# A change to a kernel

A Trainium2 kernel in Tile. Each change is traced through the code before it is run; then its result is given, and at the end why.

## The reference

~~~python
import math
import jax, jax.numpy as jnp
from jax import lax
import numpy as np
D_MODEL = 2048
BATCH = 1
SEQ = 512
DEPTH = 1
CONV_WIDTH = D_MODEL // 2
ATTN_WIDTH = D_MODEL - CONV_WIDTH
DIFF_HEAD_DIM = 64
V_HEAD_DIM = 2 * DIFF_HEAD_DIM
N_DIFF_HEADS = ATTN_WIDTH // V_HEAD_DIM
CONV_KERNEL = 31
D_FF = -(-8 * D_MODEL // (3 * 256)) * 256
IN_WIDTH = 2 * CONV_WIDTH + 3 * ATTN_WIDTH
Q_BLOCK = 128
EPS = 1e-6
LN_EPS = 1e-5
kernel_name = "hymba_conformer_conv_diff_attn_swiglu"
def rmsnorm(x, g):
    xf = x.astype(jnp.float32)
    y = xf * lax.rsqrt(jnp.mean(xf * xf, axis=-1, keepdims=True) + EPS)
    return (y * g.astype(jnp.float32)).astype(x.dtype)
def conformer_conv(u, w_dw, b_dw, ln_g, ln_b):
    a, gate = jnp.split(u, 2, axis=-1)
    h = a * jax.nn.sigmoid(gate)
    h = jnp.pad(h, ((0, 0), (CONV_KERNEL - 1, 0), (0, 0)))
    h = lax.conv_general_dilated(
        h, w_dw[:, None, :], window_strides=(1,), padding='VALID',
        dimension_numbers=('NWC', 'WIO', 'NWC'),
        feature_group_count=CONV_WIDTH) + b_dw
    hf = h.astype(jnp.float32)
    mu = jnp.mean(hf, axis=-1, keepdims=True)
    var = jnp.mean(jnp.square(hf - mu), axis=-1, keepdims=True)
    hf = (hf - mu) * lax.rsqrt(var + LN_EPS) * ln_g.astype(jnp.float32) + ln_b.astype(jnp.float32)
    return jax.nn.silu(hf).astype(u.dtype)
def diff_attention(q, k, v, lam):
    seq = q.shape[1]
    scale = DIFF_HEAD_DIM ** -0.5
    outs = []
    for i in range(seq // Q_BLOCK):
        q0 = i * Q_BLOCK
        kend = q0 + Q_BLOCK
        qb = q[:, q0:kend]
        kb = k[:, :kend]
        vb = v[:, :kend]
        s = jnp.einsum('bqhcd,bkhcd->bhcqk', qb, kb).astype(jnp.float32) * scale
        qpos = q0 + jnp.arange(Q_BLOCK)[:, None]
        kpos = jnp.arange(kend)[None, :]
        s = jnp.where(kpos <= qpos, s, -jnp.inf)
        p = jax.nn.softmax(s, axis=-1)
        a = p[:, :, 0] - lam * p[:, :, 1]
        outs.append(jnp.einsum('bhqk,bkhd->bqhd', a.astype(v.dtype), vb))
    return jnp.concatenate(outs, axis=1)
def setup_inputs(seed: int = 0) -> dict:
    key = jax.random.key(seed)
    ks = jax.random.split(key, 20)
    f32 = jnp.float32
    nrm = lambda k, shape, s: jax.random.normal(k, shape, f32) * s
    return {
        "x": nrm(ks[0], (BATCH, SEQ, D_MODEL), 1.0),
        "norm1_g": 1.0 + nrm(ks[1], (DEPTH, D_MODEL), 0.02),
        "w_in": nrm(ks[2], (DEPTH, D_MODEL, IN_WIDTH), D_MODEL ** -0.5),
        "conv_w": nrm(ks[3], (DEPTH, CONV_KERNEL, CONV_WIDTH), CONV_KERNEL ** -0.5),
        "conv_b": nrm(ks[4], (DEPTH, CONV_WIDTH), 0.02),
        "conv_ln_g": 1.0 + nrm(ks[5], (DEPTH, CONV_WIDTH), 0.02),
        "conv_ln_b": nrm(ks[6], (DEPTH, CONV_WIDTH), 0.02),
        "lam_q1": nrm(ks[7], (DEPTH, DIFF_HEAD_DIM), 0.1),
        "lam_k1": nrm(ks[8], (DEPTH, DIFF_HEAD_DIM), 0.1),
        "lam_q2": nrm(ks[9], (DEPTH, DIFF_HEAD_DIM), 0.1),
        "lam_k2": nrm(ks[10], (DEPTH, DIFF_HEAD_DIM), 0.1),
        "subln_g": 1.0 + nrm(ks[11], (DEPTH, V_HEAD_DIM), 0.02),
        "w_out": nrm(ks[12], (DEPTH, D_MODEL, D_MODEL), D_MODEL ** -0.5),
        "norm2_g": 1.0 + nrm(ks[13], (DEPTH, D_MODEL), 0.02),
        "w_gate": nrm(ks[14], (DEPTH, D_MODEL, D_FF), D_MODEL ** -0.5),
        "w_up": nrm(ks[15], (DEPTH, D_MODEL, D_FF), D_MODEL ** -0.5),
        "w_down": nrm(ks[16], (DEPTH, D_FF, D_MODEL), D_FF ** -0.5),
        "final_g": 1.0 + nrm(ks[17], (D_MODEL,), 0.02),
    }
def reference(x, norm1_g, w_in, conv_w, conv_b, conv_ln_g, conv_ln_b,
              lam_q1, lam_k1, lam_q2, lam_k2, subln_g, w_out, norm2_g,
              w_gate, w_up, w_down, final_g):
    B, S, _ = x.shape
    c2 = 2 * CONV_WIDTH
    for l in range(DEPTH):
        lam_init = 0.8 - 0.6 * math.exp(-0.3 * l)
        h = rmsnorm(x, norm1_g[l])
        z = h @ w_in[l]
        u_conv = z[..., :c2]
        q = z[..., c2:c2 + ATTN_WIDTH].reshape(B, S, N_DIFF_HEADS, 2, DIFF_HEAD_DIM)
        k = z[..., c2 + ATTN_WIDTH:c2 + 2 * ATTN_WIDTH].reshape(B, S, N_DIFF_HEADS, 2, DIFF_HEAD_DIM)
        v = z[..., c2 + 2 * ATTN_WIDTH:].reshape(B, S, N_DIFF_HEADS, V_HEAD_DIM)
        conv_out = conformer_conv(u_conv, conv_w[l], conv_b[l], conv_ln_g[l], conv_ln_b[l])
        lam = (jnp.exp(jnp.sum(lam_q1[l].astype(jnp.float32) * lam_k1[l].astype(jnp.float32)))
               - jnp.exp(jnp.sum(lam_q2[l].astype(jnp.float32) * lam_k2[l].astype(jnp.float32)))
               + lam_init)
        o = diff_attention(q, k, v, lam)
        o = rmsnorm(o, subln_g[l]) * (1.0 - lam_init)
        attn_out = o.reshape(B, S, ATTN_WIDTH)
        mix = jnp.concatenate([conv_out, attn_out], axis=-1) @ w_out[l]
        x = x + mix
        h = rmsnorm(x, norm2_g[l])
        x = x + (jax.nn.silu(h @ w_gate[l]) * (h @ w_up[l])) @ w_down[l]
    return rmsnorm(x, final_g)
_first_inputs = setup_inputs
def setup_inputs(seed=0):
    import zlib
    import numpy as np
    out = dict(_first_inputs(seed))
    spreads = {}
    factors = {'norm1_g': 2.815,
     'conv_b': 3.78,
     'conv_ln_g': 5.96,
     'conv_ln_b': 6.963,
     'lam_k1': 3.034,
     'lam_q2': 7.799,
     'lam_k2': 8.0,
     'subln_g': 5.166,
     'norm2_g': 4.402,
     'final_g': 2.836}
    for name, (base, spread) in spreads.items():
        noise = np.random.default_rng([zlib.crc32(name.encode()), seed]).standard_normal(out[name].shape)
        drawn = base * np.exp(spread * noise) if base else spread * noise
        out[name] = __import__('jax').numpy.asarray(drawn.astype(out[name].dtype))
    for name, factor in factors.items():
        out[name] = (out[name] * factor).astype(out[name].dtype)
    return out
_narrow_inputs = setup_inputs
def setup_inputs(seed=0):
    out = dict(_narrow_inputs(seed))
    wider = {'conv_ln_g': 3.1,
     'lam_q1': 12.0,
     'lam_k1': 12.0,
     'lam_k2': 3.31,
     'subln_g': 3.07,
     'final_g': 3.18}
    for name, times in wider.items():
        mean = out[name].mean()
        out[name] = (mean + times * (out[name] - mean)).astype(out[name].dtype)
    return out
_drawn_inputs = setup_inputs
def setup_inputs(seed=0):
    import zlib
    import numpy as np
    out = dict(_drawn_inputs(seed))
    spreads = {}
    factors = {}
    for name, (base, spread) in spreads.items():
        noise = np.random.default_rng([zlib.crc32(name.encode()), seed]).standard_normal(out[name].shape)
        drawn = base * np.exp(spread * noise) if base else spread * noise
        out[name] = __import__('jax').numpy.asarray(drawn.astype(out[name].dtype))
    for name, factor in factors.items():
        out[name] = (out[name] * factor).astype(out[name].dtype)
    return out
~~~

## The kernel

This version passes the check below. Lines that stand in the diff are not repeated here, as marked.

~~~python
from collections import defaultdict, deque
from contextlib import ExitStack
import concourse.bass as bass
import concourse.tile as tile
from concourse import mybir
from concourse.masks import make_identity, make_causal_mask
from concourse._compat import with_exitstack
F32 = mybir.dt.float32
F32R = mybir.dt.float32r
BF16 = mybir.dt.bfloat16
I32 = mybir.dt.int32
AF = mybir.ActivationFunctionType
ALU = mybir.AluOpType
AX = mybir.AxisListType
P = 128
S = 512
TB = S // P
D = 2048
KT = D // P
CW = 1024
CT = CW // P
CK = 31
NH = 8
HD = 64
DFF = 5632
NPAIR = DFF // 256
EPS = 1e-6
# ... lines 28 to 38 stand in the diff
    regB = ctx.enter_context(tc.tile_pool(name="regB", bufs=1))
    wts = ctx.enter_context(tc.tile_pool(name="wts", bufs=1))
    small = ctx.enter_context(tc.tile_pool(name="small", bufs=2))
    ps = ctx.enter_context(tc.tile_pool(name="ps", bufs=1, space=bass.MemoryType.PSUM))
    def r32(ap):
        return ap.bitcast(F32)
    def mm_bank():
        return ps.tile([P, 512], F32, tag="mm", bufs=5, name="mm")
    def s_bank():
        return ps.tile([P, 512], F32, tag="s", bufs=2, name="s")
    def t_bank():
        return ps.tile([P, 512], F32, tag="t", bufs=1, name="t")
    def slotB(i, dt=F32):
        return regB.tile([P, 512], dt, tag=f"b{i}", name=f"b{i}")
    def slotA(i, dt=F32R):
        return regA.tile([P, 512], dt, tag=f"a{i}", name=f"a{i}")
    pp = const.tile([P, NPAR], F32, name="pp")
    nc.sync.dma_start(pp, par)
    ident = const.tile([P, P], F32, name="ident")
    make_identity(nc, ident)
    identb = const.tile([P, P], BF16, name="identb")
    make_identity(nc, identb)
    maskb = const.tile([P, P], BF16, name="maskb")
# ... lines 62 to 73 stand in the diff
        y0 = small.tile([P, n], I32, name=f"ny{n}", tag=f"ny{n}")
        nc.vector.tensor_scalar(y0, h, -1.0, float(0x5F3759DF), op0=ALU.mult, op1=ALU.add)
        cur = y0.bitcast(F32)
        for it in range(3):
            t = small.tile([P, n], F32, name=f"nt{n}", tag=f"nt{n}")
            nc.vector.scalar_tensor_tensor(t, cur, -0.5, cur, op0=ALU.mult, op1=ALU.mult)
            t2 = small.tile([P, n], F32, name=f"nu{n}", tag=f"nu{n}")
            nc.vector.tensor_tensor(t2, t, ms, op=ALU.mult)
            nxt = y if it == 2 else small.tile([P, n], F32, name=f"nz{n}", tag=f"nz{n}")
            nc.vector.scalar_tensor_tensor(nxt, t2, 1.5, cur, op0=ALU.add, op1=ALU.mult)
            cur = nxt
    def row_broadcast(dst, rt, diag):
        d3 = diag.rearrange("p (b t) -> p b t", b=TB)
        nc.vector.tensor_tensor(
            d3,
            ident.unsqueeze(1).to_broadcast([P, TB, P]),
            rt.unsqueeze(2).to_broadcast([P, TB, P]),
            op=ALU.mult,
        )
        b = t_bank()
        nc.tensor.matmul(b, lhsT=ones, rhs=diag, start=True, stop=True)
        nc.scalar.copy(dst, b)
    def rstd_from_colsums(ssum, ones_col, eps, rt):
        b = t_bank()
        for tb in range(TB):
            nc.tensor.matmul(
                b[:, tb : tb + 1], lhsT=ssum[:, tb * P : (tb + 1) * P], rhs=ones_col, start=True, stop=True
            )
# ... lines 102 to 107 stand in the diff
    def load(src):
        t = wts.tile([P, 1024], F32, tag="raw", bufs=3, name="raw")
        nc.sync.dma_start(t, src)
        return t
    def split_w(t):
        wh = wts.tile([P, 1024], F32R, tag="wh", bufs=3, name="wh")
# ... lines 114 to 127 stand in the diff
            for s in range(2):
                def run(wh, wl, kc=kc, s=s):
                    h3 = wh.rearrange("p (k c) -> p k c", k=4)
# ... lines 131 to 199 stand in the diff
        def post(accs):
            for i in range(2):
                ct = 2 * g + i
                av = slotB(36 + 2 * (g % 2) + i)
                gv = slotB(24 + i)
                nc.vector.tensor_tensor(av, accs[i], rB[0], op=ALU.mult)
                nc.vector.tensor_tensor(gv, accs[2 + i], rB[0], op=ALU.mult)
                nc.scalar.activation(gv, gv, AF.Sigmoid)
                nc.vector.tensor_tensor(av, av, gv, op=ALU.mult)
                cacc[ct] = slotB(ct)
                def tap(d, ct=ct, h=av):
                    j = CK - 1 - d
                    w = pp[:, C_CW + ct * CK + j : C_CW + ct * CK + j + 1]
                    c = cacc[ct]
                    if d == 0:
                        b = pp[:, C_CB + ct : C_CB + ct + 1]
                        nc.vector.tensor_scalar(c, h, w, b, op0=ALU.mult, op1=ALU.add)
                    else:
                        nc.vector.scalar_tensor_tensor(c[:, d:], h[:, : S - d], w, c[:, d:], op0=ALU.mult, op1=ALU.add)
# ... lines 219 to 261 stand in the diff
        nc.vector.scalar_tensor_tensor(cacc[ct], cacc[ct], g, lnr[0], op0=ALU.mult, op1=ALU.mult)
# ... lines 263 to 272 stand in the diff
        ex = small.tile([P, 2], F32, name="lex", tag="lex", bufs=1)
        nc.scalar.activation(ex, sm, AF.Exp)
        nc.vector.tensor_tensor(lam, ex[:, 0:1], ex[:, 1:2], op=ALU.subtract)
        nc.vector.tensor_scalar(lam, lam, LAM_INIT, None, op0=ALU.add)
    vt = {}
    attn = [None] * NH
    def v_post(half):
        def post(accs):
            for tb in range(TB):
                vt[half, tb] = slotB(16 + half * TB + tb)
                nc.scalar.activation(vt[half, tb], accs[tb], AF.Copy, scale=rt1[:, tb : tb + 1])
        return post
    qk = {}
    def qk_post(g):
        def post(accs):
            for i in range(2):
                for j in range(2):
                    t = slotB(24 + 4 * (g % 2) + 2 * j + i)
                    nc.vector.tensor_tensor(t, accs[2 * j + i], rB[0], op=ALU.mult)
                    qk[2 * g + i, j] = t
        return post
    class Head:
        pass
    heads = [Head() for _ in range(NH)]
    def scores(h, qb):
        H = heads[h]
        q, k = qk[h, 0], qk[h, 1]
        kend = (qb + 1) * P
        sb = []
        for c in range(2):
            b = s_bank()
            rows = slice(c * HD, (c + 1) * HD)
            nc.tensor.matmul(b[:, :kend], lhsT=q[rows, qb * P : kend], rhs=k[rows, :kend], start=True, stop=False)
            nc.tensor.matmul(b[:, qb * P : kend], lhsT=identb, rhs=maskb, start=False, stop=True)
            sb.append(b)
        scale = HD**-0.5
        p = []
        sums = small.tile([P, 2], F32, name="sums", tag="sums", bufs=3)
        for c in range(2):
            m = small.tile([P, 1], F32, name="m", tag="m", bufs=4)
            nc.vector.tensor_reduce(m, sb[c][:, :kend], axis=AX.X, op=ALU.max)
            nm = small.tile([P, 1], F32, name="nm", tag="nm", bufs=4)
            nc.vector.tensor_scalar(nm, m, -scale, None, op0=ALU.mult)
            t = slotB(32 + 2 * (qb % 2) + c)
            nc.scalar.activation(t[:, :kend], sb[c][:, :kend], AF.Exp, bias=nm, scale=scale, accum_out=sums[:, c : c + 1])
            p.append(t)
        rs = small.tile([P, 2], F32, name="rs", tag="rs", bufs=3)
        nc.vector.reciprocal(rs, sums)
        r2 = small.tile([P, 1], F32, name="r2", tag="r2", bufs=3)
        nc.vector.tensor_tensor(r2, rs[:, 1:2], lam, op=ALU.mult)
        nc.vector.tensor_scalar(p[1][:, :kend], p[1][:, :kend], r2, None, op0=ALU.mult)
        nc.vector.scalar_tensor_tensor(
            p[0][:, :kend], p[0][:, :kend], rs[:, 0:1], p[1][:, :kend], op0=ALU.mult, op1=ALU.subtract
        )
        H.a = getattr(H, "a", {})
        H.a[qb] = p[0]
    def transpose_a(h, qb):
        H = heads[h]
        b = t_bank()
        for kb in range(qb + 1):
            nc.tensor.transpose(b[:, kb * P : (kb + 1) * P], H.a[qb][:, kb * P : (kb + 1) * P], ident)
        aT = slotB(36 + qb % 2)
        nc.scalar.copy(aT[:, : (qb + 1) * P], b[:, : (qb + 1) * P])
        H.aT = getattr(H, "aT", {})
        H.aT[qb] = aT
    def attend(h, qb):
        H = heads[h]
        b = t_bank()
        half, col = divmod(h, 4)
        for kb in range(qb + 1):
            nc.tensor.matmul(
                b[:, :P],
                lhsT=H.aT[qb][:, kb * P : (kb + 1) * P],
                rhs=vt[half, kb][:, col * P : (col + 1) * P],
                start=kb == 0,
                stop=kb == qb,
            )
        if qb == 0:
# ... lines 351 to 358 stand in the diff
            rt = small.tile([P, TB], F32, name="rto", tag="rto")
            rsqrt_newton(rt, ms, TB)
            o3 = H.o.rearrange("p (b d) -> p b d", b=TB)
            nc.vector.tensor_tensor(o3, o3, rt.unsqueeze(2).to_broadcast([P, TB, P]), op=ALU.mult)
    def transpose_o(h):
        H = heads[h]
        b = t_bank()
        for qb in range(TB):
            nc.tensor.transpose(b[:, qb * P : (qb + 1) * P], H.o[:, qb * P : (qb + 1) * P], ident)
        attn[h] = slotB(8 + h)
        nc.vector.tensor_scalar(attn[h], b, pp[:, C_SG : C_SG + 1], 1.0 - LAM_INIT, op0=ALU.mult, op1=ALU.mult)
    def mix_split(kt):
        src = cacc[kt] if kt < CT else attn[kt - CT]
# ... lines 372 to 418 stand in the diff
        def post(accs):
            gs, us = [], []
            for i in range(2):
                g = slotA(24 + i, F32)
                u = slotA(26 + i, F32)
                nc.vector.tensor_tensor(g, accs[i], rB[1], op=ALU.mult)
                nc.vector.tensor_tensor(u, accs[2 + i], rB[1], op=ALU.mult)
                nc.scalar.activation(g, g, AF.Silu)
                gs.append(g)
                us.append(u)
            for i in range(2):
                nc.vector.tensor_tensor(us[i], us[i], gs[i], op=ALU.mult)
                hidh[slot + i] = slotA(slot + i)
                hidl[slot + i] = slotA(12 + slot + i)
                split(hidh[slot + i], hidl[slot + i], us[i])
# ... lines 434 to 446 stand in the diff
        per = 1 if g < 3 else 2
        for u in range(8):
            h, qb = 2 * g + u // TB, u % TB
            n = end + u // per
            at[n].append(lambda h=h, qb=qb: scores(h, qb))
            at[n + 1].append(lambda h=h, qb=qb: transpose_a(h, qb))
# ... lines 453 to 468 stand in the diff
                lambda kc, s, pr=pair0 + i: w_gu[s][pr, kc], h2h, h2l, gu_post(pair0 + i, 2 * i)
# ... lines 470 to 507 stand in the diff
        run(*halves[i])
        if post is not None:
            post()
        budget = 3.2
        while bg and budget > 0:
            c, f = bg.popleft()
# ... lines 514 to 554 stand in the diff
    x = f["x"][0]
    w_in = f["w_in"][0]
    def pairs(w):
        n = w.shape[1] // 256
        return w.reshape(4, 4, P, n, 256).transpose(3, 0, 2, 1, 4).reshape(n, 4, P, 1024)
    def blocks(w):
        n, m = w.shape[0] // 256, w.shape[1] // 512
        return w.reshape(n, 2, P, m, 512).transpose(3, 0, 2, 1, 4).reshape(m, n, P, 1024)
    conv = np.stack([pairs(w_in[:, :CW]), pairs(w_in[:, CW : 2 * CW])], axis=2)
    qk = np.stack([pairs(w_in[:, 2 * CW : 3 * CW]), pairs(w_in[:, 3 * CW : 4 * CW])], axis=2)
    col = lambda v: v.reshape(-1, P).T
# ... lines 566 to 579 stand in the diff
        "w_out": blocks(f["w_out"][0]),
        "w_gate": pairs(f["w_gate"][0]),
        "w_up": pairs(f["w_up"][0]),
# ... lines 583 to 589 stand in the diff
    import concourse.bacc as _bacc
    import concourse.tile as _tile
    from concourse import mybir as _mybir
    from concourse.bass_utils import run_bass_kernel_spmd as _run
    nc = _bacc.Bacc("TRN2", target_bir_lowering=False, num_devices=1)
    arrays = _layout(inputs)
    ap = {
# ... lines 597 to 607 stand in the diff
~~~

## The check

Each version is built for the chip and then run in the instruction-level simulator with its race detector on. The run must end, and the outputs must be finite and agree with the reference within bounds. A version can fail by a data race, a semaphore race, a deadlock, NaN or inf, wrong values, a read of memory that it has not written, or a refusal by the build. The simulator fills memory that was never written with NaN and refuses most reads of bytes that still belong to an earlier tile. Tile gives a tile its slot at its first write; tiles of one tag take their slots in the order in which the code first writes them, while other ready work may be reordered; a deadlock over slots is found when the kernel is built.

## Change 1, to the kernel above

~~~diff
--- before.py
+++ after.py
@@ -28,11 +28,12 @@
 LN_EPS = 1e-5
 LAM_INIT = 0.8 - 0.6
 NEG = -1e30
-FF_BLOCKS = [6, 5, 5, 5, 1]
-C_G1, C_G2, C_CB, C_LG, C_LB, C_SG, C_CW = 0, 16, 32, 40, 48, 56, 57
+FF_BLOCKS = [5, 5, 5, 5, 2]
+MIX0 = 80
+C_G1, C_G2, C_GF, C_CB, C_LG, C_LB, C_SG, C_CW = 0, 16, 32, 48, 56, 64, 72, 73
 NPAR = C_CW + CT * CK
 @with_exitstack
-def decoder_layer(ctx: ExitStack, tc, x, xT, w_in, w_out, w_gu, w_dn, par, lamv, final_g, out):
+def decoder_layer(ctx: ExitStack, tc, xT, w_in, w_out, w_gu, w_dn, par, lamv, out):
     nc = tc.nc
     const = ctx.enter_context(tc.tile_pool(name="const", bufs=1))
     regA = ctx.enter_context(tc.tile_pool(name="regA", bufs=1))
@@ -62,12 +63,20 @@
     make_causal_mask(nc, maskb, mask_val=NEG)
     ones = const.tile([P, P], F32, name="ones")
     nc.vector.memset(ones, 1.0)
-    ones_cw = const.tile([P, P], F32, name="ones_cw")
+    ones_cw = const.tile([P, 1], F32, name="ones_cw")
     nc.vector.memset(ones_cw, 1.0 / CW)
+    warm = const.tile([P, 1], F32, name="warm")
+    nc.scalar.activation(warm, ones[:, :1], AF.Square)
+    eps_t = const.tile([P, 1], F32, name="eps_t")
+    nc.vector.memset(eps_t, EPS)
     ones_d = const.tile([P, 1], F32, name="ones_d")
     nc.vector.memset(ones_d, 1.0 / D)
     rB = [const.tile([P, S], F32, name=f"rB{i}", tag="rB") for i in range(1)] + [None]
     rt1 = const.tile([P, TB], F32, name="rt1")
+    def sq_tile():
+        return wts.tile([P, S], F32, tag="sq", bufs=1, name="sq")
+    def sum_tile():
+        return wts.tile([P, S], F32, tag="sum", bufs=1, name="sum")
     def rsqrt_newton(y, ms, n):
         h = small.tile([P, n], I32, name=f"nh{n}", tag=f"nh{n}")
         nc.vector.tensor_scalar(h, ms.bitcast(I32), 1, None, op0=ALU.logical_shift_right)
@@ -102,6 +111,15 @@
         ms = small.tile([P, TB], F32, name="ms", tag="ms")
         nc.vector.tensor_scalar(ms, b[:, :TB], eps, None, op0=ALU.add)
         rsqrt_newton(rt, ms, TB)
+    def add_square(eng, acc, src):
+        if acc is None:
+            new = sum_tile()
+            nc.scalar.activation(new, src, AF.Square)
+            return new
+        sq = sq_tile()
+        nc.scalar.activation(sq, src, AF.Square)
+        eng.tensor_tensor(acc, acc, sq, op=ALU.add)
+        return acc
     def split(hi, lo, src):
         nc.scalar.copy(hi, src)
         nc.vector.tensor_tensor(lo, src, r32(hi), op=ALU.subtract)
@@ -114,14 +132,16 @@
         wl = wts.tile([P, 1024], F32R, tag="wl", bufs=3, name="wl")
         split(wh, wl, t)
         return wh, wl
-    def mm3(acc, ah, al, bh, bl, stationary, first, last):
-        if stationary == "a":
-            nc.tensor.matmul(acc, lhsT=ah, rhs=bh, start=first, stop=False)
-            nc.tensor.matmul(acc, lhsT=ah, rhs=bl, start=False, stop=False)
-            nc.tensor.matmul(acc, lhsT=al, rhs=bh, start=False, stop=last)
+    def mm3(acc, ah, al, bh, bl, first, last):
+        nc.tensor.matmul(acc, lhsT=ah, rhs=bh, start=first, stop=False)
+        nc.tensor.matmul(acc, lhsT=ah, rhs=bl, start=False, stop=False)
+        nc.tensor.matmul(acc, lhsT=al, rhs=bh, start=False, stop=last)
     steps = []
     at = defaultdict(list)
     bg = deque()
+    now = [0]
+    def later(n, f):
+        at[now[0] + n].append(f)
     def feature_group(src, hi, lo, post):
         accs = []
         for kc in range(4):
@@ -131,69 +151,64 @@
                     l3 = wl.rearrange("p (k c) -> p k c", k=4)
                     if kc == 0:
                         accs.extend([mm_bank(), mm_bank()])
-                    for c in range(2):
-                        for k in range(4):
-                            kt = kc * 4 + k
-                            mm3(
-                                accs[s * 2 + c],
-                                h3[:, k, c * P : (c + 1) * P],
-                                l3[:, k, c * P : (c + 1) * P],
-                                hi[kt],
-                                lo[kt],
-                                "a",
-                                kt == 0,
-                                kt == KT - 1,
-                            )
+                    order = [(c, k) for c in range(2) for k in range(4)]
+                    if kc == 0:
+                        order.sort(key=lambda ck: ck[1])
+                    for c, k in order:
+                        kt = kc * 4 + k
+                        cut = slice(c * P, (c + 1) * P)
+                        mm3(
+                            accs[s * 2 + c], h3[:, k, cut], l3[:, k, cut], hi[kt], lo[kt], kt == 0, kt == KT - 1
+                        )
                 last = kc == 3 and s == 1
                 steps.append((src(kc, s), run, (lambda: post(accs)) if last else None))
-    def token_group(src, n, hi, lo, post):
+    def block_group(src, n, hi, lo, post, tokens):
         accs = []
         for kc in range(n):
             def run(wh, wl, kc=kc):
                 h3 = wh.rearrange("p (k c) -> p k c", k=2)
                 l3 = wl.rearrange("p (k c) -> p k c", k=2)
                 if kc == 0:
-                    accs.extend(mm_bank() for _ in range(TB))
-                for tb in range(TB):
+                    accs.extend(mm_bank() for _ in range(4))
+                for i in range(4):
+                    cut = slice(i * P, (i + 1) * P)
                     for k in range(2):
                         kt = kc * 2 + k
-                        mm3(
-                            accs[tb],
-                            hi[kt][:, tb * P : (tb + 1) * P],
-                            lo[kt][:, tb * P : (tb + 1) * P],
-                            h3[:, k],
-                            l3[:, k],
-                            "a",
-                            kt == 0,
-                            kt == 2 * n - 1,
-                        )
+                        if tokens:
+                            ops = hi[kt][:, cut], lo[kt][:, cut], h3[:, k], l3[:, k]
+                        else:
+                            ops = h3[:, k, cut], l3[:, k, cut], hi[kt], lo[kt]
+                        mm3(accs[i], *ops, kt == 0, kt == 2 * n - 1)
             steps.append((src(kc), run, (lambda: post(accs)) if kc == n - 1 else None))
     xh = [None] * KT
     xl = [None] * KT
     mixh = [None] * KT
     mixl = [None] * KT
     ssum1 = [None]
-    def load_xT(c):
-        t = load(xT[c])
-        for k in range(2):
-            kt = 2 * c + k
-            src = t[:, k * S : (k + 1) * S]
-            g = pp[:, C_G1 + kt : C_G1 + kt + 1]
-            xh[kt] = slotA(kt)
-            xl[kt] = slotA(16 + kt)
-            nc.scalar.activation(xh[kt], src, AF.Copy, scale=g)
-            nc.vector.scalar_tensor_tensor(xl[kt], src, g, r32(xh[kt]), op0=ALU.mult, op1=ALU.subtract)
-            sq = slotB(40 + kt % 4)
-            nc.scalar.activation(sq, src, AF.Square)
-            if kt == 0:
-                ssum1[0] = sq
-            else:
-                new = slotB(44 + kt % 2)
-                nc.gpsimd.tensor_tensor(new, ssum1[0], sq, op=ALU.add)
-                ssum1[0] = new
+    b = t_bank()
+    for n in range(6):
+        nc.tensor.matmul(b[:, :P], lhsT=ones, rhs=ones, start=True, stop=True)
+    xraw = [None] * KT
+    def load_xT(kt):
+        xraw[kt] = slotB(kt)
+        nc.sync.dma_start(xraw[kt], xT[kt])
+    def split_xT(kt):
+        g = pp[:, C_G1 + kt : C_G1 + kt + 1]
+        xh[kt] = slotA(kt)
+        xl[kt] = slotA(16 + kt)
+        nc.scalar.activation(xh[kt], xraw[kt], AF.Copy, scale=g)
+        nc.vector.scalar_tensor_tensor(xl[kt], xraw[kt], g, r32(xh[kt]), op0=ALU.mult, op1=ALU.subtract)
+    def square_xT(kt):
+        t = xraw[kt]
+        nc.scalar.activation(t, t, AF.Square)
+        if kt == 1:
+            ssum1[0] = sum_tile()
+        if kt >= 1:
+            prev = xraw[0] if kt == 1 else ssum1[0]
+            nc.gpsimd.tensor_tensor(ssum1[0], prev, t, op=ALU.add)
     def finish_rms1():
         rstd_from_colsums(ssum1[0], ones_d, EPS, rt1)
-        row_broadcast(rB[0], rt1, slotB(46))
+        later(1, lambda: row_broadcast(rB[0], rt1, sq_tile()))
     cacc = [None] * CT
     csum = [None]
     def conv_post(g):
@@ -219,43 +234,38 @@
                 for j in range(CK):
                     bg.append((0.6, lambda j=j, tap=tap: tap(j)))
                 def add_sum(ct=ct):
-                    if ct == 0:
-                        csum[0] = cacc[0]
-                    else:
-                        new = slotB(44 + ct % 2)
-                        nc.gpsimd.tensor_tensor(new, csum[0], cacc[ct], op=ALU.add)
-                        csum[0] = new
+                    if ct == 1:
+                        csum[0] = sum_tile()
+                    if ct >= 1:
+                        prev = cacc[0] if ct == 1 else csum[0]
+                        nc.gpsimd.tensor_tensor(csum[0], prev, cacc[ct], op=ALU.add)
                 bg.append((0.0, add_sum))
             if g == 3:
-                bg.append((0.0, ln_mean))
+                bg.append((0.0, lambda: later(2, ln_mean)))
         return post
     lnm = [None]
     lnr = [None]
     def ln_mean():
         b = t_bank()
-        nc.tensor.matmul(b, lhsT=ones_cw, rhs=csum[0], start=True, stop=True)
+        nc.tensor.matmul(b, lhsT=ones, rhs=csum[0], start=True, stop=True)
         lnm[0] = slotB(46)
-        nc.scalar.copy(lnm[0], b)
+        nc.scalar.activation(lnm[0], b, AF.Copy, scale=1.0 / CW)
+        csum[0] = None
         for ct in range(CT):
             bg.append((0.6, lambda ct=ct: ln_center(ct)))
-        bg.append((1.5, ln_rstd))
+        bg.append((0.0, lambda: later(2, ln_rstd)))
+    def ln_center(ct):
+        nc.vector.tensor_tensor(cacc[ct], cacc[ct], lnm[0], op=ALU.subtract)
+        csum[0] = add_square(nc.gpsimd, csum[0], cacc[ct])
+    def ln_rstd():
+        rt = small.tile([P, TB], F32, name="rtln", tag="rtln")
+        rstd_from_colsums(csum[0], ones_cw, LN_EPS, rt)
+        later(1, lambda: ln_scale(rt))
+    def ln_scale(rt):
+        lnr[0] = slotB(47)
+        row_broadcast(lnr[0], rt, sq_tile())
         for ct in range(CT):
             bg.append((0.6, lambda ct=ct: ln_out(ct)))
-    def ln_center(ct):
-        nc.vector.tensor_tensor(cacc[ct], cacc[ct], lnm[0], op=ALU.subtract)
-        sq = slotB(40 + ct % 4)
-        nc.scalar.activation(sq, cacc[ct], AF.Square)
-        if ct == 0:
-            csum[0] = sq
-        else:
-            new = slotB(44 + ct % 2)
-            nc.gpsimd.tensor_tensor(new, csum[0], sq, op=ALU.add)
-            csum[0] = new
-    def ln_rstd():
-        rt = small.tile([P, TB], F32, name="rtln", tag="rtln")
-        rstd_from_colsums(csum[0], ones_cw[:, :1], LN_EPS, rt)
-        lnr[0] = slotB(47)
-        row_broadcast(lnr[0], rt, slotB(46))
     def ln_out(ct):
         g = pp[:, C_LG + ct : C_LG + ct + 1]
         b = pp[:, C_LB + ct : C_LB + ct + 1]
@@ -263,10 +273,10 @@
         nc.scalar.activation(cacc[ct], cacc[ct], AF.Silu, bias=b)
     lam = const.tile([P, 1], F32, name="lam")
     def compute_lam():
-        lv = small.tile([P, 4 * HD], F32, name="lv", tag="lv", bufs=1)
+        lv = slotB(30)[:, : 4 * HD]
         nc.sync.dma_start(lv, lamv.partition_broadcast(P))
         l4 = lv.rearrange("p (a b d) -> p a b d", a=2, b=2)
-        pr = small.tile([P, 2, HD], F32, name="lpr", tag="lpr", bufs=1)
+        pr = slotB(31)[:, : 2 * HD].rearrange("p (a d) -> p a d", a=2)
         nc.vector.tensor_tensor(pr, l4[:, :, 0], l4[:, :, 1], op=ALU.mult)
         sm = small.tile([P, 2], F32, name="lsm", tag="lsm", bufs=1)
         nc.vector.tensor_reduce(sm, pr, axis=AX.X, op=ALU.add)
@@ -351,8 +361,8 @@
             H.o = slotB(38 + h % 2)
             H.oss = small.tile([P, TB], F32, name="oss", tag="oss", bufs=2)
         nc.vector.tensor_copy(H.o[:, qb * P : (qb + 1) * P], b[:, :P])
-        junk = wts.tile([P, 512], F32, name="junk2", tag="junk", bufs=1)
-        nc.scalar.activation(junk[:, :P], b[:, :P], AF.Square, accum_out=H.oss[:, qb : qb + 1])
+        junk = wts.tile([P, P], F32, name="junk", tag="junk", bufs=1)
+        nc.scalar.activation(junk, b[:, :P], AF.Square, accum_out=H.oss[:, qb : qb + 1])
         if qb == TB - 1:
             ms = small.tile([P, TB], F32, name="ms", tag="ms")
             nc.vector.tensor_scalar(ms, H.oss, 1.0 / P, EPS, op0=ALU.mult, op1=ALU.add)
@@ -372,47 +382,37 @@
         mixh[kt] = slotA(kt)
         mixl[kt] = slotA(16 + kt)
         split(mixh[kt], mixl[kt], src)
-    xres = {}
-    ss2 = const.tile([P, TB, 4], F32, name="ss2")
+    xres = [None] * KT
+    ssum2 = [None]
     h2h = [None] * KT
     h2l = [None] * KT
     def load_xres(cb):
-        for tb in range(TB):
-            xres[tb, cb] = slotB(32 + (8 + 4 * cb + tb) % 16)
-            nc.sync.dma_start(xres[tb, cb], x[tb * P : (tb + 1) * P, cb * 512 : (cb + 1) * 512])
-    def wout_post(cb, base):
+        for f in range(4):
+            kt = cb * 4 + f
+            xres[kt] = slotB(32 + (8 + kt) % 16)
+            nc.sync.dma_start(xres[kt], xT[kt])
+    def wout_post(cb):
         def post(accs):
-            for tb in range(TB):
-                r = xres[tb, cb]
-                nc.vector.tensor_tensor(r, accs[tb], r, op=ALU.add)
-                junk = wts.tile([P, 512], F32, name="junk2", tag="junk", bufs=1)
-                nc.scalar.activation(junk, r, AF.Square, accum_out=ss2[:, tb, cb : cb + 1])
             for f in range(4):
-                at[base + f].append(lambda f=f: transpose_x2(cb, f))
+                kt = cb * 4 + f
+                r = xres[kt]
+                nc.vector.tensor_tensor(r, accs[f], r, op=ALU.add)
+                g = pp[:, C_G2 + kt : C_G2 + kt + 1]
+                h2h[kt] = slotB(kt, F32R)
+                h2l[kt] = slotB(16 + kt, F32R)
+                nc.scalar.activation(h2h[kt], r, AF.Copy, scale=g)
+                nc.vector.scalar_tensor_tensor(h2l[kt], r, g, r32(h2h[kt]), op0=ALU.mult, op1=ALU.subtract)
+                ssum2[0] = add_square(nc.vector, ssum2[0], r)
             if cb == 3:
-                at[base + 4].append(finish_rms2)
+                later(2, finish_rms2)
         return post
-    def transpose_x2(cb, f):
-        kt = cb * 4 + f
-        b = s_bank()
-        for tb in range(TB):
-            nc.tensor.transpose(b[:, tb * P : (tb + 1) * P], xres[tb, cb][:, f * P : (f + 1) * P], ident)
-        g = pp[:, C_G2 + kt : C_G2 + kt + 1]
-        h2h[kt] = slotB(kt, F32R)
-        h2l[kt] = slotB(16 + kt, F32R)
-        nc.scalar.activation(h2h[kt], b, AF.Copy, scale=g)
-        nc.vector.scalar_tensor_tensor(h2l[kt], b, g, r32(h2h[kt]), op0=ALU.mult, op1=ALU.subtract)
-    def rms_newton(rt, ss, n):
-        ms = small.tile([P, n], F32, name=f"msr{n}", tag=f"msr{n}")
-        nc.vector.tensor_scalar(ms, ss, 1.0 / D, EPS, op0=ALU.mult, op1=ALU.add)
-        rsqrt_newton(rt, ms, n)
     def finish_rms2():
-        s4 = small.tile([P, TB], F32, name="s4", tag="s4")
-        nc.vector.tensor_reduce(s4, ss2, axis=AX.X, op=ALU.add)
         rt = small.tile([P, TB], F32, name="rt2", tag="rt2")
-        rms_newton(rt, s4, TB)
+        rstd_from_colsums(ssum2[0], ones_d, EPS, rt)
+        later(1, lambda: rB2(rt))
+    def rB2(rt):
         rB[1] = const.tile([P, S], F32, name="rB1", tag="rB")
-        row_broadcast(rB[1], rt, slotA(24, F32))
+        row_broadcast(rB[1], rt, sq_tile())
     hidh = {}
     hidl = {}
     def gu_post(pair, slot):
@@ -434,13 +434,14 @@
         return post
     def dn_post(cb):
         def post(accs):
-            for tb in range(TB):
-                nc.vector.tensor_tensor(xres[tb, cb], accs[tb], xres[tb, cb], op=ALU.add)
+            for f in range(4):
+                r = xres[cb * 4 + f]
+                nc.vector.tensor_tensor(r, accs[f], r, op=ALU.add)
         return post
     for g in range(4):
         feature_group(lambda kc, s, g=g: w_in[0][g, kc, s], xh, xl, conv_post(g))
-    token_group(lambda kc: w_in[1][0, kc], 8, xh, xl, v_post(0))
-    token_group(lambda kc: w_in[1][1, kc], 8, xh, xl, v_post(1))
+    block_group(lambda kc: w_in[1][0, kc], 8, xh, xl, v_post(0), True)
+    block_group(lambda kc: w_in[1][1, kc], 8, xh, xl, v_post(1), True)
     for g in range(4):
         feature_group(lambda kc, s, g=g: w_in[2][g, kc, s], xh, xl, qk_post(g))
         end = len(steps)
@@ -453,16 +454,16 @@
             at[n + 2].append(lambda h=h, qb=qb: attend(h, qb))
             if qb == TB - 1:
                 at[n + 3].append(lambda h=h: transpose_o(h))
-                if h >= 6:
-                    at[n + 3].append(lambda h=h: mix_split(CT + h))
+                if h >= 4:
+                    at[max(n + 3, MIX0)].append(lambda h=h: mix_split(CT + h))
     n0 = len(steps)
-    for kt in range(KT - 2):
-        at[n0 - 2 + kt // 3].append(lambda kt=kt: mix_split(kt))
+    assert n0 == MIX0
+    for kt in range(CT + 4):
+        at[n0 - 6 + 2 * (kt // 4) + kt % 4 // 2].append(lambda kt=kt: mix_split(kt))
     for cb in range(4):
         at[n0 + 8 * cb].append(lambda cb=cb: load_xres(cb))
-        token_group(lambda kc, cb=cb: w_out[cb, kc], 8, mixh, mixl, wout_post(cb, n0 + 8 * cb + 8))
+        block_group(lambda kc, cb=cb: w_out[cb, kc], 8, mixh, mixl, wout_post(cb), False)
     pair0 = 0
-    tail_pairs = FF_BLOCKS[-1]
     for n_pairs in FF_BLOCKS:
         for i in range(n_pairs):
             feature_group(
@@ -470,38 +471,60 @@
             )
         if pair0 + n_pairs < NPAIR:
             for cb in range(4):
-                token_group(
-                    lambda kc, cb=cb, p0=pair0: w_dn[p0 + kc, cb], n_pairs, hidh, hidl, dn_post(cb)
+                block_group(
+                    lambda kc, cb=cb, p0=pair0: w_dn[p0 + kc, cb], n_pairs, hidh, hidl, dn_post(cb), False
                 )
         pair0 += n_pairs
     n_main = len(steps)
     LOAD_AHEAD, SPLIT_AHEAD = 3, 2
+    TAIL = FF_BLOCKS[-1]
     raws, halves = {}, {}
-    def ensure(i):
-        for j in range(len(raws), min(i + LOAD_AHEAD + 1, len(steps))):
-            raws[j] = load(steps[j][0])
-        for j in range(len(halves), min(i + SPLIT_AHEAD + 1, len(steps))):
-            halves[j] = split_w(raws[j])
-    for c in range(2):
-        load_xT(c)
-    raws[0] = load(steps[0][0])
-    halves[0] = split_w(raws[0])
-    for c in range(2, 4):
-        load_xT(c)
-    raws[1] = load(steps[1][0])
-    halves[1] = split_w(raws[1])
-    for c in range(4, 8):
-        load_xT(c)
+    srcs = [step[0] for step in steps]
+    srcs += [w_dn[NPAIR - TAIL + p, cb] for cb in range(4) for p in range(TAIL)]
+    def ensure(i, cut=True):
+        for j in range(len(raws), min(i + LOAD_AHEAD + 1, len(srcs))):
+            raws[j] = load(srcs[j])
+        if cut:
+            for j in range(len(halves), min(i + SPLIT_AHEAD + 1, len(srcs))):
+                halves[j] = split_w(raws[j])
+    for n in range(2):
+        load_xT(2 * n)
+        raw = wts.tile([P, 1024], F32, tag="raw", bufs=3, name="raw")
+        wh = wts.tile([P, 1024], F32R, tag="wh", bufs=3, name="wh")
+        wl = wts.tile([P, 1024], F32R, tag="wl", bufs=3, name="wl")
+        for half in range(2):
+            cut = slice(half * 512, (half + 1) * 512)
+            nc.sync.dma_start(raw[:, cut], steps[n][0][:, cut])
+            if half == 0:
+                load_xT(2 * n + 1)
+        raws[n], halves[n] = raw, (wh, wl)
+    for n in range(2):
+        wh, wl = halves[n]
+        for half in range(2):
+            cut = slice(half * 512, (half + 1) * 512)
+            if n == 0:
+                split_xT(2 * half)
+            split(wh[:, cut], wl[:, cut], raws[n][:, cut])
+            if n == 0:
+                split_xT(2 * half + 1)
+    for kt in range(4, 8):
+        load_xT(kt)
+        split_xT(kt)
+    raws[2] = load(steps[2][0])
+    for kt in range(8, 12):
+        load_xT(kt)
+    raws[3] = load(steps[3][0])
+    for kt in range(12, KT):
+        load_xT(kt)
+    at[1].append(lambda: [split_xT(kt) for kt in range(8, 12)])
+    at[2].append(lambda: [split_xT(kt) for kt in range(12, 16)])
+    for n in range(4):
+        at[1 + n].append(lambda n=n: [square_xT(kt) for kt in range(4 * n, 4 * n + 4)])
+    at[6].append(finish_rms1)
     compute_lam()
-    fg = []
     for i in range(n_main):
+        now[0] = i
         ensure(i)
-        if i == 4:
-            finish_rms1()
-        if i == n_main - 40:
-            for cb in range(4):
-                fg.append(slotA(28 + cb, F32))
-                nc.sync.dma_start(fg[cb], final_g[cb * 512 : (cb + 1) * 512].partition_broadcast(P))
         for f in at.pop(i, []):
             f()
         _, run, post = steps[i]
@@ -514,41 +537,116 @@
             f()
             budget -= c
     assert not bg and not at, (len(bg), list(at))
-    tails = []
-    for cb in range(4):
-        t = load(w_dn[NPAIR - 1, cb])
+    HS = S // 2
+    LATE = 4
+    POOL_OUT = (2, 5)
+    keep = tc.keep_in_program_order
+    warm2 = small.tile([P, 1], F32, name="warm2", tag="warm2")
+    sqs = [[sum_tile()], [sq_tile()]]
+    tails = {}
+    def half_slice(half):
+        return slice(half * HS, (half + 1) * HS)
+    def tail_weights(cb):
+        for p in range(TAIL):
+            n = n_main + TAIL * cb + p
+            if cb == 0:
+                ensure(n - SPLIT_AHEAD)
+                wh, wl = (t.rearrange("p (k c) -> p k c", k=2) for t in halves[n])
+                tails.update({(cb, 2 * p + k): (wh[:, k], wl[:, k]) for k in range(2)})
+                continue
+            for k in range(2):
+                b = 8 * (cb - 1) + 4 * p + 2 * k
+                wh, wl = slotB(b, F32R), slotB(b + 1, F32R)
+                split(wh, wl, raws[n][:, k * 512 : (k + 1) * 512])
+                tails[cb, 2 * p + k] = wh, wl
+    def products(half, kt):
+        cut = half_slice(half)
+        cb, f = divmod(kt, 4)
+        c = slice(f * P, (f + 1) * P)
+        acc = mm_bank()
+        for k in range(2 * TAIL):
+            wh, wl = tails[cb, k]
+            mm3(acc[:, :HS], wh[:, c], wl[:, c], hidh[k][:, cut], hidl[k][:, cut], k == 0, k == 2 * TAIL - 1)
+        r = xres[kt][:, cut]
+        keep(nc.vector.tensor_tensor(r, acc[:, :HS], r, op=ALU.add))
+        sq = sqs[half][0][:, :HS] if kt == 0 else slotB(24 + kt % 8)[:, :HS]
+        keep(nc.scalar.activation(sq, r, AF.Square))
+        if kt >= KT - LATE:
+            sqs[half].append(sq)
+        elif kt > 0:
+            total = sqs[half][0][:, :HS]
+            keep(nc.gpsimd.tensor_tensor(total, total, sq, op=ALU.add))
+        if kt // 2 in POOL_OUT:
+            keep(nc.scalar.activation(r, r, AF.Copy, scale=pp[:, C_GF + kt : C_GF + kt + 1]))
+    stats = [None, None]
+    def finish(half):
+        stat = t_bank()
+        for n, t in enumerate(sqs[half]):
+            for b in range(2):
+                nc.tensor.matmul(
+                    stat[:, b : b + 1],
+                    lhsT=t[:, b * P : (b + 1) * P],
+                    rhs=ones_d,
+                    start=n == 0 and b == 0,
+                    stop=n == LATE and b == 1,
+                )
+        f = [small.tile([P, 2], F32, name=f"fin{n}", tag=f"fin{n}") for n in range(5)]
+        keep(nc.scalar.activation(f[0], stat[:, :2], AF.Sqrt, bias=eps_t))
+        keep(nc.vector.tensor_scalar(f[1], stat[:, :2], EPS, -0.5, op0=ALU.add, op1=ALU.mult))
+        keep(nc.vector.reciprocal(f[2], f[0]))
+        keep(nc.vector.tensor_tensor(f[3], f[1], f[2], op=ALU.mult))
+        keep(nc.vector.tensor_tensor(f[3], f[3], f[2], op=ALU.mult))
+        keep(nc.vector.scalar_tensor_tensor(f[4], f[3], 1.5, f[2], op0=ALU.add, op1=ALU.mult))
+        diag = slotA(24 + half, F32)[:, :HS]
+        keep(
+            nc.vector.tensor_tensor(
+                diag.rearrange("p (b t) -> p b t", b=2),
+                ident.unsqueeze(1).to_broadcast([P, 2, P]),
+                f[4].unsqueeze(2).to_broadcast([P, 2, P]),
+                op=ALU.mult,
+            )
+        )
+        stats[half] = diag
+    rbs = [None, None]
+    def spread(half):
+        b = s_bank()
+        nc.tensor.matmul(b[:, :HS], lhsT=ones, rhs=stats[half], start=True, stop=True)
+        rb = slotA(26 + half, F32)[:, :HS]
+        keep(nc.scalar.copy(rb, b[:, :HS]))
+        rbs[half] = b[:, :HS], rb
+    def outputs(half, n):
+        cut = half_slice(half)
+        y = slotA((16 if half else 4) + n, F32)
         for k in range(2):
-            wh, wl = slotB(4 * cb + 2 * k, F32R), slotB(4 * cb + 2 * k + 1, F32R)
-            split(wh, wl, t[:, k * 512 : (k + 1) * 512])
-            tails.append((wh, wl))
-    for tb in range(TB):
-        fs = small.tile([P, 4], F32, name="fs", tag="fs", bufs=2)
-        for cb in range(4):
-            acc = mm_bank()
-            for k in range(2):
-                mm3(
-                    acc,
-                    hidh[k][:, tb * P : (tb + 1) * P],
-                    hidl[k][:, tb * P : (tb + 1) * P],
-                    *tails[2 * cb + k],
-                    "a",
-                    k == 0,
-                    k == 1,
-                )
-            r = xres[tb, cb]
-            nc.vector.tensor_tensor(r, acc, r, op=ALU.add)
-            junk = wts.tile([P, 512], F32, name="junk2", tag="junk", bufs=1)
-            nc.scalar.activation(junk, r, AF.Square, accum_out=fs[:, cb : cb + 1])
-        s1 = small.tile([P, 1], F32, name="s1", tag="s1", bufs=2)
-        nc.vector.tensor_reduce(s1, fs, axis=AX.X, op=ALU.add)
-        rt = small.tile([P, 1], F32, name="rtf", tag="rtf", bufs=2)
-        rms_newton(rt, s1, 1)
-        for cb in range(4):
-            r = xres[tb, cb]
-            nc.vector.scalar_tensor_tensor(
-                r, r, rt, fg[cb], op0=ALU.mult, op1=ALU.mult
-            )
-            nc.sync.dma_start(out[tb * P : (tb + 1) * P, cb * 512 : (cb + 1) * 512], r)
+            kt = 2 * n + k
+            yk = y[:, k * HS : (k + 1) * HS]
+            if n in POOL_OUT:
+                keep(nc.gpsimd.tensor_tensor(yk, xres[kt][:, cut], rbs[half][1], op=ALU.mult))
+            else:
+                g = pp[:, C_GF + kt : C_GF + kt + 1]
+                keep(nc.vector.scalar_tensor_tensor(yk, xres[kt][:, cut], g, rbs[half][0], op0=ALU.mult, op1=ALU.mult))
+        nc.sync.dma_start(out[half, n], y)
+    for kt in range(KT):
+        if kt % 4 == 0:
+            if kt == 0:
+                tail_weights(0)
+                keep(nc.scalar.activation(warm2, eps_t, AF.Sqrt))
+            if kt < 12:
+                ensure(n_main + TAIL * (kt // 4 + 1) + TAIL - 1 - LOAD_AHEAD, False)
+                tail_weights(kt // 4 + 1)
+        products(0, kt)
+    for kt in range(KT):
+        products(1, kt)
+        if kt == 1:
+            finish(0)
+        if kt == 3:
+            spread(0)
+        if 4 <= kt < 12:
+            outputs(0, kt - 4)
+    finish(1)
+    spread(1)
+    for n in range(8):
+        outputs(1, n)
 def _layout(i):
     import numpy as np
     f = {k: np.asarray(v) for k, v in i.items()}
@@ -566,14 +664,13 @@
     cw = f["conv_w"][0].T.reshape(CT, P, CK).transpose(1, 0, 2).reshape(P, CT * CK)
     par = np.concatenate(
         [
-            col(f["norm1_g"][0]), col(f["norm2_g"][0]), col(f["conv_b"][0]), col(f["conv_ln_g"][0]),
+            col(f["norm1_g"][0]), col(f["norm2_g"][0]), col(f["final_g"]), col(f["conv_b"][0]), col(f["conv_ln_g"][0]),
             col(f["conv_ln_b"][0]), col(f["subln_g"][0]), cw,
         ],
         axis=1,
     )
     arrays = {
-        "x": x,
-        "xT": x.T.reshape(8, 2, P, S).transpose(0, 2, 1, 3).reshape(8, P, 1024),
+        "xT": x.T.reshape(KT, P, S),
         "w_conv": conv,
         "w_v": blocks(w_in[:, 4 * CW :]),
         "w_qk": qk,
@@ -583,7 +680,6 @@
         "w_down": blocks(f["w_down"][0]).transpose(1, 0, 2, 3),
         "par": par,
         "lamv": np.concatenate([f[k][0] for k in ("lam_q1", "lam_k1", "lam_q2", "lam_k2")]),
-        "final_g": f["final_g"],
     }
     return {k: np.ascontiguousarray(v) for k, v in arrays.items()}
 def kernel(**inputs):
@@ -597,11 +693,12 @@
         k: nc.dram_tensor(f"{k}_dram", a.shape, _mybir.dt.from_np(a.dtype), kind="ExternalInput").ap()
         for k, a in arrays.items()
     }
-    out = nc.dram_tensor("out_dram", (S, D), F32, kind="ExternalOutput").ap()
+    out = nc.dram_tensor("out_dram", (2, 8, P, 512), F32, kind="ExternalOutput").ap()
     with _tile.TileContext(nc) as tc:
         decoder_layer(
-            tc, ap["x"], ap["xT"], (ap["w_conv"], ap["w_v"], ap["w_qk"]), ap["w_out"],
-            (ap["w_gate"], ap["w_up"]), ap["w_down"], ap["par"], ap["lamv"], ap["final_g"], out,
+            tc, ap["xT"], (ap["w_conv"], ap["w_v"], ap["w_qk"]), ap["w_out"],
+            (ap["w_gate"], ap["w_up"]), ap["w_down"], ap["par"], ap["lamv"], out,
         )
     r = _run(nc, [{f"{k}_dram": a for k, a in arrays.items()}], core_ids=[0])
-    return r.results[0]["out_dram"].reshape(1, S, D)
+    y = r.results[0]["out_dram"].reshape(2, 8, P, 2, S // 2)
+    return y.transpose(0, 4, 1, 3, 2).reshape(1, S, D)
~~~

### Trace

1. Hunks in order.
- Constants: `FF_BLOCKS` becomes [5,5,5,5,2], `MIX0 = 80`, and `C_GF` is inserted into `pp`.
- New small tiles `warm`, `eps_t`; new tags `sq`, `sum` (bufs 1, 2 KiB each); `add_square`.
- `mm3` loses an argument; `feature_group` is reordered at kc 0; `block_group` replaces `token_group`.
- Six warm-up matmuls in tag `t`; `xraw` in b0..b15, squared in place.
- Conv sums move to `sum`; the LayerNorm stages are deferred with `later`.
- `lv`, `pr` move to b30, b31; `junk` shrinks.
- `xres` becomes feature-major in b40..b47, b32..b39; rms2 uses column sums.
- `mix_split` times move.
- The prologue is rewritten (tags raw, wh, wl).
- The tail is rewritten in two token halves; the output layout changes.

2. Constants. `par` has 16+16+16+8+8+8+1 = 73 columns before `cw`, matching offsets 0,16,32,48,56,64,72,73. Steps: conv 32, V 16, qk 32 give 80 = `MIX0`. The blocks sum to 22 = 5632/256. With at most 5 pairs, `hidh` uses a0..a9 and `hidl` a12..a21, clear of a24..a27.

3. Space. Added: `sq` and `sum`, 4096 B. Removed: 1536 B of `junk`, 1024 B `lv`, 512 B `lpr`, 508 B `ones_cw`. b40..b47 still serve `xres`. Growth is under 1 KiB; the total is not formed here.

4. Prologue slots. Does `raws[3]` deadlock with three raw slots? It needs raw 0 released, and raw 0's readers are the splits into wh0/wl0, which need only earlier DMAs. In step 0 `ensure(0)` adds no load and splits raw 2 into the third wh slot. `ensure(1)` loads raw 4 (raw 1 is free) and splits raw 3, which needs wh0, freed by run 0, which needs only `xh[0..3]`. Run 0 and 1 use kt 0..3, runs 2 and 3 use kt 4..7 (prologue), run 4 uses kt 8..11 (`at[1]`), run 6 uses kt 12..15 (`at[2]`). Every split is traced before use.

5. In-place squares. `at[1]` runs split 8..11, then squares 0..3; squares 8..11 come at step 3, 12..15 at step 4, all after their splits. `ssum1` is complete at step 4. `finish_rms1` at step 6 writes `rt1`; `row_broadcast` runs at step 7 before `run` and `post`, so `rB[0]` is written before `conv_post(0)` reads it. `cacc[ct] = slotB(ct)` is first written from step 7, after `xraw` is dead. `lv` in b30 and `pr` in b31 are consumed long before `qk_post(1)`.

6. Background queue. Each tap costs 0.6 against 3.2, so six run per step, continuously from step 7. 248 taps end at step 7+41 = 48, where the last `add_sum` and `later(2, ln_mean)` also run. `av` slots: group 2's post at step 23 rewrites b36/b37; 96 taps are done by step 22, above the 62 of group 0. Group 3's post at step 31 has 144 done against 124. `ln_mean` at 50 reads the old `sum` tile before `csum[0] = None`; centres run at 50 and 51, `ln_rstd` at 53, `ln_scale` at 54, `ln_out` at 54 and 55. The first `scores` is at step 56, so b36..b39 are free. The sum of `ones` times 1/CW gives the mean; `ones_cw` as a column gives the variance per token.

7. `mix_split` timing. kt 0..11 fall at 74,74,75,75,76,76,77,77,78,78,79,79. They overwrite a(kt), still `xh`? The last qk group is steps 72..79, and step 72+2kc+s reads kt 4kc..4kc+3. kt 0..3 are last read at 73, kt 4..7 at 75, kt 8..11 at 77, each before the overwrite. `attn[3]`: group 1 ends at 64, u=7 gives 71+3 = 74, before 79. Heads 4, 5, 6, 7 split at 80, 82, 84, 86, appended after `transpose_o`; h=4's transposes at 78. `w_out` reads kt 12,13 at step 86 and kt 14,15 at 87. All are defined in time.

8. `xres` and `h2`. cb 0 loads b40..b43 at step 80, cb 1 b44..b47 at 88 (`lnm`, `lnr` dead since 55), cb 2 b32..b35 at 96, after attention ends at 86. `h2h` kt 0..3 at step 87 overwrite b0..b3 and b16..b19, where `cacc` was split by 75 and `vt` last read at 85. With `tokens` false, `lhsT` is a 128-feature cut of the weight and `rhs` the mix tile: features by tokens, matching `xT[kt]`. `finish_rms2` runs at 113, `rB2` at 114, and the first `gu_post` at 119 reads `rB[1]`.

9. Tail weights. `srcs` holds index n_main+2cb+p. The last main step loads up to n_main+2 and splits up to n_main+1, so `tail_weights(0)` finds both halves. At kt 0, `ensure(n_main+0, False)` loads n_main+3; at kt 4, n_main+4 and +5; at kt 8, +6 and +7. Raw n_main+3 takes the slot of n_main, already split. The split targets are b0..7, b8..15, b16..23, free once the last gate/up group ends; squares use b24..b31. The two wh slots of cb 0 stay live and no further wh tile is requested.

10. Square tiles. Late squares kt 12..15 sit in b28..b31. Do half 1's products overwrite them before `finish(0)`? It is traced after kt 1 of half 1, which has touched only the `sq` tag and b25; b28 is rewritten at kt 4. `sqs[half]` has 1+4 entries, matching `LATE`.

11. `finish`, PSUM bits. Only the first matmul has `start`. The Trainium skill, PSUM — Partial Sum Buffer, gives this idiom: the first flag clears the bank's bits, and a later group in disjoint columns overwrites where its bit is clear. Column 1 overwrites at n=0 and adds afterwards; MATMULs complete in program order. ACT and DVE both read `stat`; Tile serialises two engines on one bank within a tensor. The arithmetic is y(1.5 − 0.5·ms·y²), one Newton step after Sqrt and reciprocal.

12. Outputs. kt 4,5,10,11 are scaled by `C_GF` in `products` after their Square on the same tile, and GpSimd then reads only SBUF (`rbs[half][1]`). The DVE path has one PSUM tensor input. Half 0 writes a4..a11, half 1 a16..a23; the live `hidh` a0..a3 and `hidl` a12..a15 are untouched. `outputs(0, n)` reads columns 0..255, finished in the first loop. Host: (half, n, p, k, t) goes to (half, t, n, k, p), so token = 256·half+t and feature = 128(2n+k)+p.

13. `keep_in_program_order` is not described by the Trainium skill. Each kept instruction depends only on instructions traced earlier, so program order closes no cycle. The `mm` tag has five banks, and in the tail each is released by a DVE add that waits only on instructions traced earlier.

14. Weighing. No certain fault was found. The riskiest new access is the overwrite of a8..a11 at steps 78 and 79 next to the qk reads, closed by `at[n0 - 6 + 2 * (kt // 4) + kt % 4 // 2]`, which places it after step 77. Remaining risks are SBUF space and the shared accumulation in `stat`. The version is expected to pass.

Verdict before the run: it passes the check (chance of passing: 72 in 100).

### Result

The version passed the check.

## Why change 1 passed

A near version produced NaN or inf:

~~~text
output 0 (1, 512, 2048): relative error nan (under 2e-2 is asked for); farthest at (0, 0, 256): nan for 0.5748217105865479; 262144 of 1048576 elements are not finite
~~~

From that version to this one:

~~~diff
--- before.py
+++ after.py
@@ -642,6 +642,6 @@
         if kt == 3:
             spread(0)
-        if kt >= 4 and kt % 3 != 0:
-            outputs(0, (kt - 4) * 2 // 3)
+        if 4 <= kt < 12:
+            outputs(0, kt - 4)
     finish(1)
     spread(1)
~~~

The output `out_dram` has shape (2, 8, P, 512). Each block `out[half, n]` is written only by the `nc.sync.dma_start(out[half, n], y)` in `outputs`. The rule comes from the code and the check: all 16 blocks must be written, because the simulator fills unwritten memory with NaN.

Half 1 is covered by `for n in range(8)`. Half 0 is interleaved into the second `products` loop, where an index is easiest to miss. The lines `if 4 <= kt < 12: outputs(0, kt - 4)` give n = 0..7 once each, all after `spread(0)` at kt 3.

The near version's condition `kt >= 4 and kt % 3 != 0` selects kt = 4, 5, 7, 8, 10, 11, 13, 14. There `(kt - 4) * 2 // 3` gives n = 0, 0, 2, 2, 4, 4, 6, 6, so blocks 1, 3, 5 and 7 of half 0 are never stored. Four blocks of 128 × 512 make 262144 elements, the count in the message. The host mapping puts token 0, feature 256 at half 0, n = 1, k = 0, p = 0, which is the reported (0, 0, 256). On a chip those blocks would be left unwritten as well (not run).

The trace in hindsight. Step 12 decided it. "Half 0 writes a4..a11" implies n = 0..7, but the loop `outputs(0, kt - 4)` was not run by hand, and step 14 ranked another access as the riskiest.

Step 8 has one false figure. For b16..b19 it says "`vt` last read at 85". Those slots are `vt[0, tb]`, last read by head 3 at step 73; step 85 belongs to b20..b23. The conclusion stands.

Step 3 did not form the space total, and step 13 guessed at `keep_in_program_order`. The pass settles space, that ordering and the shared accumulation in `stat` for the build and the simulator only.

To carry over. When output stores are interleaved into another loop through a condition and a computed index, list the index for every trip and confirm that each output block appears exactly once.
